# A change to a kernel

A Trainium2 kernel in Tile. Each change is traced through the code before it is run; then its result is given, and at the end why.

## The inputs

From the reference program:

~~~python
D_MODEL = 2048
BATCH = 1
SEQ = 512
DEPTH = 1
CHUNK = 64
PLE_DIM = 256
EPS = 1e-6
ATT_HEAD_DIM = 64
ATT_WIDTH = D_MODEL // 2
ATT_HEADS = ATT_WIDTH // ATT_HEAD_DIM
BAND_CHUNKS = 9
MAX_REL_DIST = 256
GLA_HEADS = 4
GLA_WIDTH = D_MODEL // 2
GLA_DV = GLA_WIDTH // GLA_HEADS
GLA_KEY_WIDTH = GLA_WIDTH // 2
GLA_DK = GLA_KEY_WIDTH // GLA_HEADS
GLA_GATE_RANK = 16
GLA_GATE_TAU = 16.0
MIX_WIDTH = ATT_WIDTH + GLA_WIDTH
IN_SPLITS = (ATT_WIDTH, ATT_WIDTH, ATT_WIDTH,
             GLA_KEY_WIDTH, GLA_KEY_WIDTH,
             GLA_WIDTH, GLA_WIDTH,
             GLA_GATE_RANK)
IN_PROJ_WIDTH = sum(IN_SPLITS)
D_FF = 5632
CONV_WIDTH = 3
kernel_name = "hybrid_chunked_attn_gla_convffn_ple"
_drawn_inputs = setup_inputs
def setup_inputs(seed: int = 0) -> dict:
    key = jax.random.key(seed)
    ks = jax.random.split(key, 20)
    f32 = jnp.float32
    def nrm(k, shape, scale):
        return jax.random.normal(k, shape, f32) * scale
    def gain(k, shape):
        return 1.0 + 0.05 * jax.random.normal(k, shape, f32)
    return {
        "x": nrm(ks[0], (BATCH, SEQ, D_MODEL), 1.0),
        "p": nrm(ks[1], (DEPTH, BATCH, SEQ, PLE_DIM), 1.0),
        "norm_mix_w": gain(ks[2], (DEPTH, D_MODEL)),
        "w_in": nrm(ks[3], (DEPTH, D_MODEL, IN_PROJ_WIDTH), D_MODEL ** -0.5),
        "att_rel_bias": nrm(ks[4], (DEPTH, ATT_HEADS, 2 * MAX_REL_DIST + 1), 0.3),
        "w_gla_gate_up": nrm(ks[5], (DEPTH, GLA_GATE_RANK, GLA_KEY_WIDTH), GLA_GATE_RANK ** -0.5),
        "b_gla_gate": nrm(ks[6], (DEPTH, GLA_KEY_WIDTH), 0.5),
        "gla_norm_w": gain(ks[7], (DEPTH, GLA_DV)),
        "w_out": nrm(ks[8], (DEPTH, MIX_WIDTH, D_MODEL), MIX_WIDTH ** -0.5),
        "norm_ffn_w": gain(ks[9], (DEPTH, D_MODEL)),
        "w_ffn_up": nrm(ks[10], (DEPTH, D_MODEL, 2 * D_FF), D_MODEL ** -0.5),
        "w_ffn_conv": nrm(ks[11], (DEPTH, CONV_WIDTH, 2 * D_FF), CONV_WIDTH ** -0.5),
        "b_ffn_conv": nrm(ks[12], (DEPTH, 2 * D_FF), 0.02),
        "w_ffn_down": nrm(ks[13], (DEPTH, D_FF, D_MODEL), D_FF ** -0.5),
        "norm_ple_w": gain(ks[14], (DEPTH, D_MODEL)),
        "w_ple_gate": nrm(ks[15], (DEPTH, D_MODEL, D_MODEL), D_MODEL ** -0.5),
        "w_ple_proj": nrm(ks[16], (DEPTH, PLE_DIM, D_MODEL), PLE_DIM ** -0.5),
        "final_norm_w": gain(ks[17], (D_MODEL,)),
    }
def setup_inputs(seed=0):
    import zlib
    import numpy as np
    out = dict(_drawn_inputs(seed))
    spreads = {}
    factors = {'gla_norm_w': 2.707, 'b_ffn_conv': 4.21, 'norm_ple_w': 21.289, 'att_rel_bias': 3.219}
    for name, (base, spread) in spreads.items():
        noise = np.random.default_rng([zlib.crc32(name.encode()), seed]).standard_normal(out[name].shape)
        drawn = base * np.exp(spread * noise) if base else spread * noise
        out[name] = __import__('jax').numpy.asarray(drawn.astype(out[name].dtype))
    for name, factor in factors.items():
        out[name] = (out[name] * factor).astype(out[name].dtype)
    return out
~~~

## The kernel

This version passes the check below. Parts that the changes do not touch are left out, as marked.

~~~python
from contextlib import ExitStack
import concourse.bass as bass
import concourse.tile as tile
from concourse import mybir
from concourse.masks import make_identity
from concourse._compat import with_exitstack
F32 = mybir.dt.float32
F32R = mybir.dt.float32r
I32 = mybir.dt.int32
AF = mybir.ActivationFunctionType
ALU = mybir.AluOpType
P = 128
T = 512
D = 2048
KD = D // P
CHUNK = 64
NCH = T // CHUNK
TT = T // P
EPS = 1e-6
DFF = 5632
FB = DFF // P
CHUNKS = (16, 14, 14)
TAU = 16.0
NEG = -1.0e30
OPS = ("R11", "R21", "R22", "N1", "T3", "N2", "T4")
PRODUCTS = {"P1": ("L11", "R11", "A"), "P2": ("L12", "R21", "B"), "P6": ("S2", "N2", "A"), "P5": ("S1", "N1", "C"),
            "P7": ("S3", "T3", "A"), "P3": ("S4", "R22", "C"), "P4": ("L22", "T4", "A"),
            "PP": ("L11", None, None)}
PLAIN = ("P1", "P2", "P6", "P5", "P7", "P3", "P4")
HALVES = ("P1", "P2", "P6", "P7", "P4", "P5", "P3")
RINGS = {"wr": ("r0", "r1", "r2"), "w": ("w0", "w1", "w2")}
# ... lines 32 to 38 stand in the diff
def encoder_block(ctx: ExitStack, tc: tile.TileContext, A, out):
    nc = tc.nc
    PSUM = bass.MemoryType.PSUM
    cp = ctx.enter_context(tc.tile_pool(name="const", bufs=1))
    tp = ctx.enter_context(tc.tile_pool(name="tmp", bufs=1))
    pg = ctx.enter_context(tc.tile_pool(name="pages", bufs=1))
    dp = ctx.enter_context(tc.tile_pool(name="dram", bufs=1, space=bass.MemoryType.DRAM))
    pctx = ExitStack()
    pm = pctx.enter_context(tc.tile_pool(name="pm", bufs=4, space=PSUM))
    pa = pctx.enter_context(tc.tile_pool(name="pa", bufs=4, space=PSUM))
    class InOrder:
        def __init__(self, engine):
            self.engine, self.on = engine, False
        def __getattr__(self, name):
            f = getattr(self.engine, name)
            def call(*args, **kw):
                ins = f(*args, **kw)
                if self.on:
# ... lines 57 to 83 left out
    def page(ring, name, dt=F32, shape=(P, 1024)):
        tags = rings[ring]
        i = counts.get(ring, 0)
        counts[ring] = i + 1
        tag = tags[i % len(tags)]
        return page_pool(tag).tile(list(shape), dt, tag=tag, name=name)
    late = []
    def page_pool(tag):
        return late[0] if tag in LATE else pg
# ... lines 93 to 97 left out
    def wtile(src, name, parts=1, between=None):
        n = src.shape[1]
        raw = page("wr", name + "_r")
        both = page("w", name + "_s", F32R, SPLIT)
        hi, lo = both[:, 48:1072], both[:, 1072:2096]
        w = n // parts
        for i in range(parts):
# ... lines 105 to 107 left out
            nc.sync.dma_start(raw[:, c], src[:, c])
# ... lines 109 to 111 left out
    def split(dst, src):
        nc.scalar.activation(dst[:, 0, :], src, AF.Copy)
        nc.vector.tensor_tensor(dst[:, 1, :], src, dst[:, 0, :].bitcast(F32), ALU.subtract)
    def split_scaled(dst, src, col):
        nc.scalar.activation(dst[:, 0, :], src, AF.Copy, scale=col)
        nc.vector.scalar_tensor_tensor(dst[:, 1, :], src, col, dst[:, 0, :].bitcast(F32), ALU.mult, ALU.subtract)
    def sq_acc(src, first, cl=slice(0, T)):
        if first:
            act.activation(acc[:, cl], src, AF.Square)
        else:
            s = tp.tile([P, T], F32, tag="sq", name="sq")[:, cl]
            act.activation(s, src, AF.Square)
            vec.tensor_tensor(acc[:, cl], acc[:, cl], s, ALU.add)
    def rstd_tok(parts, n, dst):
        nt = parts[0].shape[1] // P
        ms = psum_aux("ms")
        for t in range(nt):
            for i, sumsq in enumerate(parts):
# ... lines 130 to 171 left out
    def place(kt, half):
        t = first[kt // 4] if half and kt < 8 else front.x["R11" if kt < 8 else "R22" if half else "R21", kt % 8 // 4]
# ... lines 174 to 182 left out
    def vproj(src, c, evict, begins=False, between=None):
        ps = [psum_mm(f"v{c}_{t}") for t in range(TT)]
        for kp in range(KD // 2):
            xs = []
            if begins and kp > 0:
                xs.append(load_input(2 * kp))
            hi, lo = wtile(src[c, kp], f"wv{c}_{kp}", 2 if begins and kp < 2 else 1,
                           (lambda: xs.append(load_input(0))) if begins and kp == 0 else None)
            if begins:
                xs.append(load_input(2 * kp + 1))
                sq_acc(xs[0], kp == 0)
                sq_acc(xs[1], False)
                if kp == KD // 2 - 1:
                    first_stats()
            if between is not None:
                between(kp)
            for j in range(2):
                kt = 2 * kp + j
                wh = hi[:, j * T:(j + 1) * T]
                wl = lo[:, j * T:(j + 1) * T]
                for t in range(TT):
                    x = place(kt, t // 2)
                    sl = slice(t % 2 * P, t % 2 * P + P)
                    nc.tensor.matmul(ps[t], x[:, 0, sl], wh, start=kt == 0, stop=False)
                    nc.tensor.matmul(ps[t], x[:, 0, sl], wl, start=False, stop=False)
                    nc.tensor.matmul(ps[t], x[:, 1, sl], wh, start=False, stop=kt == KD - 1)
        for t in range(TT):
            evict(t, ps[t])
    def first_stats():
        rstd_tok([acc], D, rtok)
        nc.scalar.activation(rb, rstd_bc(rtok), AF.Copy)
    xa, xb = [], []
    def scratch(name, shape):
        return dp.tile(list(shape), F32, name=name)
# ... lines 217 to 232 stand in the diff
        vec.tensor_tensor(ops["T3"], b1, a1, ALU.subtract)
        store("T3")
        vec.scalar_tensor_tensor(ops["N2"], ops["N1"], -1.0, b1, ALU.mult, ALU.subtract)
        store("N2")
        vec.scalar_tensor_tensor(ops["T4"], ops["N2"], -1.0, b0, ALU.mult, ALU.subtract)
        store("T4")
        return ops
    X_TAGS = [(op, g) for op in ("R11", "R21", "N2", "N1", "T3", "R22", "T4") for g in range(2)]
    def xtile(op, g, name, dt=F32R):
        pool = xa[0] if X_TAGS.index((op, g)) < 6 else xb[0]
        return pool.tile([P, 2, 1024], dt, tag=f"{op}{g}", name=name)
    mixd = operand_scratch("mix", 8)
    ppd = scratch("ppd", (8, 2, P, T))
    nbank = [0]
    aux_tags = ["b4", "b5", "b6", "b7"]
    def aux_bank(name):
        nbank[0] += 1
        return pp_.tile([P, T], F32, tag=aux_tags[nbank[0] % len(aux_tags)], name=name)
    class Stage:
        def __init__(self, name, units, kb, xd, weights, after, sums, edge, last=PLAIN, begin=None, begin_at=0,
                     chained=False, pace=None, late=(), single=False, groups=None, head=None):
            head = head or edge
            self.name, self.kb, self.xd, self.weights, self.after = name, kb, xd, weights, after
            self.begin, self.begin_at, self.pace, self.late = begin, begin_at, pace, late
            self.chained, self.tail, self.quarter = chained, [None, None], None
            self.n = (4, kb - 4 - 2 * chained)
            self.x = {}
            n = len(units)
            self.units = [Unit(self, u, last if i >= n - 2 else PLAIN, head if i < 2 else edge if i >= n - 2 else sums)
                          for i, u in enumerate(units)]
            for i in range(n):
                self.units[i].pos = i
            if single:
                self.groups = [[self.units[i] for i in g] for g in groups or [(i,) for i in range(n)]]
                return
            self.units[0].first = True
            for i in range(2):
                self.units[i].head = i
                self.units[n - 2 + i].last = i
            self.groups = [self.units[:2]] + [[u] for u in self.units[2:-2]] + [self.units[-2:]]
        def load(self, op, g):
# ... lines 274 to 276 left out
            nc.sync.dma_start(t[:, 1, :w].bitcast(F32), self.xd[op, g][:, :w])
        def split(self, op, g, body=True, tails=(0, 1)):
# ... lines 279 to 284 left out
            if self.chained and g == 1:
                for i in tails:
                    c, src = slice(512 + 256 * i, 768 + 256 * i), self.tail[i][op]
                    act.activation(t[:, 0, c], src, AF.Copy)
                    vec.tensor_tensor(t[:, 1, c], src, t[:, 0, c].bitcast(F32), ALU.subtract)
    NEEDS = {"own": ("L11", "L12", "S1", "S3", "L22"), "dma": ("L11", "L12", "S1", "S2*", "S3", "L22"), "dve": ("L11", "L12", "L21", "L22", "S1*", "S2*"),
             "mem": ("L11", "L12", "S2", "S1", "S3", "S4", "L22"),
             "s3": ("L11", "L12", "L21", "L22", "S1*", "S2*")}
    class Unit:
        def __init__(self, stage, u, order, sums):
            self.stage, self.u, self.order, self.sums = stage, u, order, sums
            self.first, self.head, self.last = False, None, None
            self.w, self.tag = {}, {}
            self.kind, self.lead = None, self
            if sums == "mem":
                self.uses = {name: 1 for name in NEEDS["mem"]}
# ... lines 301 to 314 left out
    def memory_sums(unit):
        n = unit.stage.kb * P
        w = lambda q: unit.stage.weights(unit.u, q)
        for q in ("S1", "S2", "S3", "S4"):
            in_memory[unit, q] = dp.tile([P, n], F32, name=f"{unit.stage.name}{unit.u}{q}")
        S = lambda q: in_memory[unit, q]
        def first(q, src):
            tc.keep_in_program_order(nc.sync.dma_start(S(q), src, max_dma_last_dim=n))
        def added(q, src):
            tc.keep_in_program_order(nc.gpsimd.dma_start(S(q), src, accum_op=ALU.add, max_dma_last_dim=n))
        return [lambda: first("S1", w("L21")), lambda: added("S1", w("L22")), lambda: first("S3", w("L21")),
                lambda: first("S2", S("S1")), lambda: added("S2", w("L11")), lambda: added("S3", w("L11")),
                lambda: first("S4", S("S2")), lambda: added("S4", w("L12"))]
    def retire(tag):
        if tag in free:
            free.remove(tag)
        else:
            retired.append(tag)
    def release(tag):
        if tag in retired:
            retired.remove(tag)
        else:
            free.append(tag)
            issue()
    def raw_page(unit, name):
        unit.tag[name] = free.pop(0)
        t = page_pool(unit.tag[name]).tile([P, 1024], F32, tag=unit.tag[name], name=name.lower())
        unit.w[name] = t
# ... lines 343 to 346 left out
    def issue():
        kept, i = 0, 0
        while i < len(wanted):
# ... lines 350 to 359 left out
            src = lambda q: unit.stage.weights(unit.u, q)
            if name[0] == "L" or unit.sums == "mem":
                src = src if name[0] == "L" else lambda q: in_memory[unit, q]
                d = nc.sync.dma_start(t, src(name))
                if unit.stage is stages[-1] and unit.last is not None:
                    tc.keep_in_program_order(d)
            else:
                nc.sync.dma_start(t, src("L21"))
                nc.gpsimd.dma_start(t, src("L22" if name == "S1" else "L11"), accum_op=ALU.add)
# ... lines 369 to 405 left out
    def prep_high(i, own=None):
        if i >= len(steps):
            return None
        unit, prod = steps[i]
# ... lines 410 to 412 left out
        if prod == unit.order[0] and unit.sums not in ("own", "dma", "mem"):
# ... lines 414 to 422 left out
        key = name if unit.sums == "mem" else key
# ... lines 424 to 426 left out
        else:
            both = page("w", "wsplit", F32R, SPLIT)
            at = SHIFT.get(unit.kind, 3)
            hi, lo = both[:, at:at + 1024], both[:, at + 1024:at + 2048]
        act.activation(hi[:, :n], raw[:, :n], AF.Copy)
        unit.w[prod] = hi, lo
# ... lines 433 to 438 left out
    banks = [f"b{i}" for i in range(3)]
# ... lines 440 to 442 left out
    def product(unit, prod, between={}):
# ... lines 444 to 463 left out
    def value_product(unit, op, t, hi, lo, fresh):
        for j in range(2):
            begin = fresh and j == 0
            kw = {} if begin else {"skip_group_check": True}
            for p in range(3):
                for k in range(4):
                    x = unit.stage.x[op, unit.half][:, p % 2, k * 256 + j * P:k * 256 + j * P + P]
                    w = (hi, hi, lo)[p][:, k * 256:k * 256 + 256]
                    ten.matmul(t[:, j * 256:j * 256 + 256], x, w, start=begin and p == k == 0, stop=p == 2 and k == 3, **kw)
    def value_collect(unit, prod):
# ... lines 474 to 478 left out
        if unit.lead.left[b] == 0:
            banks.append(tag)
        quarter, sign = QUARTERS[prod]
        s, h = int(quarter[1]) - 1, int(quarter[2]) - 1
        if h not in unit.pages:
            unit.pages[h] = page("x" if h else "u", "vo").rearrange("p (j f) -> p j f", j=2)
        for j in range(2):
            dst, src = unit.pages[h][:, j, s * 256:s * 256 + 256], t[:, j * 256:j * 256 + 256]
            r = (rtok if sign > 0 else gla["minus"])[:, 2 * h + j:2 * h + j + 1]
            if quarter not in unit.have:
                act.activation(dst, src, AF.Copy, scale=r)
            else:
                vec.scalar_tensor_tensor(dst, src, r, dst, ALU.mult, ALU.add)
# ... lines 492 to 494 left out
    def collect(unit, prod):
# ... lines 496 to 503 left out
        if unit.left[b] == 0:
            banks.append(tag)
        if unit.o is None:
            unit.o = page("u", "u").rearrange("p (s t) -> p s t", s=2)
# ... lines 508 to 519 left out
    streams = [x_in] + [scratch(f"x{i}d", (8, P, 2, T)) for i in range(1, 4)]
    h2d, h3d = operand_scratch("h2", 8), operand_scratch("h3", 8)
    gd = [operand_scratch(f"g{i}", n // 2) for i, n in enumerate(CHUNKS)]
    x3d = scratch("x3d", (8, P, 2, T))
    def load_x(src, unit):
        unit.xs = page("c", "xs").rearrange("p (s t) -> p s t", s=2)
        nc.sync.dma_start(unit.xs, src[unit.u])
# ... lines 527 to 529 left out
    def squares(unit, at, c=slice(0, T)):
        def square(s):
            if unit.first and s == 0:
                act.activation(acc[:, c], unit.xs[:, s, c], AF.Square)
            else:
                sqt[unit, s] = tp.tile([P, T], F32, tag="sq", name="sq")[:, c]
                act.activation(sqt[unit, s], unit.xs[:, s, c], AF.Square)
        def add(s):
            if (unit, s) in sqt:
                vec.tensor_tensor(acc[:, c], acc[:, c], sqt[unit, s], ALU.add)
        return [(at + i, k, lambda f=f, s=s: f(s)) for i, k, f, s in ((0, 2, square, 0), (1, 1, add, 0), (1, 2, square, 1),
                                                                      (2, 1, add, 1))]
# ... lines 542 to 546 left out
    def last_quarter(nxt, col):
        def quarter(unit, name):
            m, s, h = unit.u, int(name[1]) - 1, int(name[2]) - 1
            c = slice(256 * h, 256 * h + 256)
            a0, a1, b0, b1 = (unit.o[:, i // 2, 256 * (i % 2):256 * (i % 2) + 256] for i in range(4))
            if name == "C11":
                t = page("x", "tp").rearrange("p (o t) -> p o t", o=4)
                nxt().tail[unit.last] = dict(R11=a0, R21=b0, R22=b1, N1=t[:, 0, :], T3=t[:, 1, :], N2=t[:, 2, :], T4=t[:, 3, :])
            t = nxt().tail[unit.last]
            def add():
                vec.tensor_tensor(unit.xs[:, s, c], unit.o[:, s, c], unit.xs[:, s, c], ALU.add)
            def scale():
                act.activation(unit.o[:, s, c], unit.xs[:, s, c], AF.Copy, scale=col[:, m + 8 * s:m + 8 * s + 1])
            def parts():
                if name == "C12":
                    vec.tensor_tensor(t["N1"], a0, a1, ALU.subtract)
                    vec.scalar_tensor_tensor(t["N2"], t["N1"], -1.0, b1, ALU.mult, ALU.subtract)
                    vec.tensor_tensor(t["T3"], b1, a1, ALU.subtract)
                if name == "C21":
                    vec.scalar_tensor_tensor(t["T4"], t["N2"], -1.0, b0, ALU.mult, ALU.subtract)
            agenda[now[0] + 1] += [(1, add), (2, scale)]
            agenda[now[0] + 2].append((1, parts))
        return quarter
    def after_norm(dst, xd, col):
        def after(unit):
# ... lines 572 to 578 stand in the diff
    rb2 = rb[:, None, :].broadcast_to([P, 2, T])
    held = {}
    def after_up(unit):
        f = unit.u
        def scale():
            vec.tensor_tensor(unit.o, unit.o, rb2, ALU.mult)
            unit.c = page("c", "cv").rearrange("p (s t) -> p s t", s=2)
        def tap(s, j):
            blk = s * FB + f
            u, c = unit.o[:, s, :], unit.c[:, s, :]
            if j == 2:
                act.activation(c, u, AF.Identity, scale=cw[:, blk, 2:3], bias=cw[:, blk, 3:4])
            else:
                d = 2 - j
                vec.scalar_tensor_tensor(c[:, d:], u[:, :T - d], cw[:, blk, j:j + 1], c[:, d:], ALU.mult, ALU.add)
        def gate():
            g = unit.c[:, 1, :]
            vec.tensor_tensor(g, unit.c[:, 0, :], g, ALU.mult)
        def join():
            ci, k, second = unit.slot
            if second:
                store_pair(gd[ci], k, held[0], unit.c[:, 1, :])
            else:
                held[0] = unit.c[:, 1, :]
        if unit.pos - len(unit.stage.units) in unit.stage.late:
            return [(0, 1, scale), (1, 1, lambda: [tap(0, 2), tap(1, 2)]), (2, 1, lambda: [tap(0, 1), tap(0, 0)]),
                    (3, 1, lambda: act.activation(unit.c[:, 0, :], unit.c[:, 0, :], AF.Gelu_apprx_tanh)),
                    (3, 3, lambda: [tap(1, 1), tap(1, 0)]), (4, 1, gate), (5, 1, join)]
        return [(0, 1, scale), (0, 2, lambda: [tap(0, 2), tap(1, 2)]), (1, 1, lambda: [tap(0, 1), tap(0, 0)]),
                (1, 2, lambda: act.activation(unit.c[:, 0, :], unit.c[:, 0, :], AF.Gelu_apprx_tanh)),
                (2, 1, lambda: [tap(1, 1), tap(1, 0)]), (3, 1, gate), (4, 1, join)]
    def load_gate(unit):
        load_x(streams[3], unit)
        unit.pp = page("x", "ppl").rearrange("p (s t) -> p s t", s=2)
        nc.sync.dma_start(unit.pp, ppd[unit.u].rearrange("s p t -> p s t"))
    def after_gate(unit):
        o, xs = unit.o, unit.xs
        return [(0, 1, lambda: vec.tensor_tensor(o, o, rb2, ALU.mult)),
                (0, 2, lambda: act.activation(o, o, AF.Sigmoid)),
                (1, 1, lambda: vec.tensor_tensor(o, o, unit.pp, ALU.mult)),
                (2, 1, lambda: vec.tensor_tensor(xs, xs, o, ALU.add)),
                (3, 3, lambda: weighted(nfin, unit)),
# ... lines 621 to 627 stand in the diff
            for second in range(2):
                f = f0 + k + second * n // 2
                order.append(f)
                slots[f] = (ci, k, second)
        f0 += n
    stages.append(Stage("up", order, 8, h2d, lambda f, q: A["w_up"][f + FB * (q[1] == "2"), int(q[2]) - 1], after_up,
                        "own", "own", chained=True, pace=(22, 5.8), late={-3: 2, -2: 6, -1: 12}, head="mem"))
    stages[0].quarter = last_quarter(lambda: stages[4], nffn)
    for u in stages[1].units:
        u.slot = slots[u.u]
    vad, ond = scratch("vad", (8, P, TT, P)), scratch("ond", (4, P, 2, T))
    vgd = scratch("vgd", (4, P, TT, 256))
    ps_ = []
    def product3(po, hi, lo, x, first, last):
        ten.matmul(po, hi, x[:, 0, :], start=first, stop=False)
        ten.matmul(po, hi, x[:, 1, :], start=False, stop=False)
        ten.matmul(po, lo, x[:, 0, :], start=False, stop=last)
    def embedding(unit):
        hi, lo = unit.w["PP"]
        for i in range(4):
            if i % 2 == 0:
                tag = PP_PAGES[2 * unit.u + i // 2]
                o = page_pool(tag).tile([P, 1024], F32, tag=tag, name="pp_o").rearrange("p (s t) -> p s t", s=2)
# ... lines 651 to 661 left out
    def attend(unit):
        b, M = unit.u, {}
# ... lines 664 to 666 left out
        def load_e():
            if not bias:
                bias.append(pg.tile([P, 2, T], F32, tag="r7", name="bias"))
# ... lines 670 to 693 left out
        def scores(h):
            for s in range(2):
                psc = M["psc", s, h] = psum_aux("psc")
                for i, qt in enumerate(TILES[h]):
# ... lines 698 to 702 left out
        def soft(h):
            t, at = tile_("sc", 1024, bufs=2), 0
            for s in range(2):
                for i, qt in enumerate(TILES[h]):
                    n = P * (qt + 1)
                    sc = M["sc", s, qt] = t[:, at:at + n]
                    mx = M["mx", s, qt] = tile_("mx", 4, bufs=8)
                    at += n
# ... lines 711 to 720 left out
        def turn(h):
            for s in range(2):
                ptr = M["ptr", s] = psum_aux("ptr")
                for i, qt in enumerate(TILES[h]):
# ... lines 725 to 731 left out
        def values(h):
            if h == 0:
                M["y"] = pp_.tile([P, T], F32, tag="b3", name="py")
            for i, qt in enumerate(TILES[h]):
                for kt in range(qt + 1):
                    for s in range(2):
                        o = (2 * i + kt) * P
                        ten.matmul(M["y"][s * 64:(s + 1) * 64, qt * P:(qt + 1) * P], M["V"][:, kt, s * 64:(s + 1) * 64],
                                   M["PT"][:, s, o:o + P], start=kt == 0, stop=kt == qt)
        def result():
            if b % 2 == 0:
                ypair[:] = [page("c", "yp").rearrange("p (s t) -> p s t", s=2)]
            act.activation(ypair[0][:, b % 2, :], M["y"], AF.Copy)
        items = [(1, 1, lambda: vec.tensor_tensor(o, o, rb2, ALU.mult)), (2, 0, load_e), (2, 2, high), (3, 1, low), (4, 1, mask), (5, 0, load_v), (11, 1, result)]
        if b % 2:
            items.append((12, 1, lambda: store_pair(mixd, b // 2, ypair[0][:, 0, :], ypair[0][:, 1, :])) if b < 7 else
                         (12, 6, lambda: tails.__setitem__(0, store_pair(None, 0, ypair[0][:, 0, :], ypair[0][:, 1, :]))))
        for h in range(3):
            items += [(t + h, k, lambda f=f, h=h: f(h)) for t, k, f in (
                (5, 6, scores), (6, 1, soft), (7, 1, normal), (7, 5, turn), (8, 1, evict), (8, 4, values))]
        return items
# ... lines 753 to 766 stand in the diff
                (1 if g < 2 else 0, 1.5, lambda: act.activation(unit.o, unit.o, AF.Silu))] + (
                    [(4, 1, times), (5, 1, pair)] if g < 2 else [(1, 1, times), (1, 3, pair)] if g == 2 else
                    [(0, 3, times), (0, 4, pair)])
    gla = {}
    def gt(name, tag, cols=T):
        return gla["pool"].tile([P, cols], F32, tag=tag, name=name)
    def gla_constants():
        gla["minus"] = gt("minus", "minus", TT)
        vec.tensor_scalar(gla["minus"], rtok, -1.0, None, ALU.mult)
        gla["reset"] = reset = gt("reset", "reset")
        nc.gpsimd.memset(reset, 1.0)
        nc.gpsimd.memset(reset.rearrange("p (c j) -> p c j", j=CHUNK)[:, :, 0:1], 0.0)
        gla["causal"] = causal = gla["pool"].tile([P, P], I32, name="causal")
        nc.gpsimd.memset(causal, 1)
        nc.gpsimd.affine_select(causal, causal, pattern=[[1, P]], compare_op=ALU.is_ge, fill=0, base=0, channel_multiplier=-1)
        gla["at"] = gt("attnT", "attnT")
        nc.gpsimd.memset(gla["at"], 0.0)
        gla["up"] = gt("up2", "up2")[0:32]
        nc.sync.dma_start(gla["up"], A["gate_up"])
    by_chunk = lambda x: x.rearrange("p (c j) -> p c j", j=CHUNK)
    def gla_head(unit):
        hd, M = unit.u - 16, {}
# ... lines 789 to 825 left out
        def gates_begin():
            i = base[unit]
            for t, k, f in ((0, 0, load_v), (0, 6, logits), (1, 2, softplus), (1, 3, least), (2, 2, logs), (3, 1, sums),
                            (4, 1, powers), (4, 3, falls), (6, 1, decays)):
                agenda[i + t].append((k, f))
# ... lines 831 to 858 left out
        def masked():
            vec.copy_predicated(gla["at"].rearrange("p (t j) -> p t j", j=P),
# ... lines 861 to 872 left out
        def outputs(vb):
            po = M["po", vb] = psum_aux("po")
            for t in range(TT):
                sl = slice(t * P, (t + 1) * P)
                ten.matmul(po[:, sl], M["V"][:, t, vb * P:vb * P + P], gla["at"][:, sl], start=True, stop=t == 0)
                if t > 0:
                    ten.matmul(po[:, sl], M["S"][t][:, vb * P:(vb + 1) * P], M["eb"][:, sl], start=False, stop=True)
        def evict(vb):
            if vb == 0:
                M["o"] = (page("x", "og") if hd == 3 else pg.tile([P, 1024], F32, tag="r7", name="og")).rearrange("p (v t) -> p v t", v=2)
# ... lines 883 to 905 left out
        unit.early = gates_begin
# ... lines 907 to 931 left out
    front = Stage("in", [0, 1, 2, 3, 4, 5, 6, 7, 10, 11], 8, None, front_weights, front_after, "dma", "dma", single=True)
    linear.x = front.x
    for u in linear.units:
        if u.u >= 20:
            u.kind, u.half, u.c = "v", u.u % 2, (u.u - 20) // 2
            u.pages = {}
            if u.half:
                u.lead = linear.units[u.pos - 1]
                u.banks = u.lead.banks
    embed = Stage("pp", [0, 1, 2, 3], 8, None, lambda u, q: A["w_ple_proj"][u], lambda u: [], "dma", "dma", single=True)
    for u in embed.units:
        u.order, u.uses, u.made, u.kind = ("PP",), dict(L11=1), set(), "pp"
    mids = streams[1:3] + [scratch("x2d_", (8, P, 2, T)), streams[3]]
    for ci, n in enumerate(CHUNKS):
        stages.append(Stage(f"dn{ci}", list(range(8)), n // 2, gd[ci], blk2(A[f"w_dn{ci}"]),
                            after_add(mids[ci + 1]) if ci < 2 else after_norm(streams[3], h3d, nple),
                            "dve", "own", begin=lambda u, s=mids[ci]: load_x(s, u), begin_at=0 if ci else 8, late={}, head="own" if ci == 1 else "mem"))
    stages.append(Stage("pg", list(range(8)), 8, h3d, blk2(A["w_ple_gate"]), after_gate, "own", "own", last=HALVES,
                        begin=load_gate, begin_at=9, chained=True, pace=(15, 5.3), late={}, head="mem"))
    stages[4].quarter = last_quarter(lambda: stages[8], nple)
# ... lines 952 to 958 stand in the diff
    for st in stages:
        for group in st.groups:
            base[group[0]] = base[group[-1]] = len(steps)
            steps += [(u, p) for p in group[0].order for u in group]
            for u in group:
# ... lines 964 to 970 stand in the diff
        i0 = base[a.units[-1]]
        for n, p in enumerate(PLAIN):
            op = PRODUCTS[p][1]
            for g in range(2):
                start = 2 * n + 2 + g
                if g and b.chained:
                    start = max(start, 5)
                at = 2 * n + (11 if g else 8)
                if g and b.chained and op in ("R21", "T4"):
                    at = max(at, 14 if op == "R21" else 15)
                agenda[i0 + start].append((0, lambda b=b, op=op, g=g: b.load(op, g)))
                agenda[i0 + at].append((3, lambda b=b, op=op, g=g: b.split(op, g)))
    for st in (linear, front):
        for u in st.units:
            if 16 <= u.u < 20:
                items = gla_head(u)
# ... lines 987 to 993 stand in the diff
        for g in range(2):
            kept = (op, g) == ("T3", 1)
            agenda[i0 + (13 if kept else n + 1 + g)].append((0, lambda op=op, g=g: wo.load(op, g)))
# ... lines 997 to 1003 stand in the diff
        return raw
    def embedding_split(raw, t):
        ps_[:] = [t.rearrange("p h (k t) -> p k h t", k=2)]
        act.activation(t[:, 0, :], raw, AF.Copy)
        vec.tensor_tensor(t[:, 1, :], raw, t[:, 0, :].bitcast(F32), ALU.subtract)
    raws = {}
    agenda[i0 + 2].append((0, lambda: raws.update(p=embedding_load(pg.tile([P, 1024], F32, tag="r7", name="pT")))))
    agenda[i0 + 5].append((1, lambda: embedding_split(raws["p"], xtile("T3", 1, "ps"))))
    def attention_done():
        actx.close()
        late.append(ctx.enter_context(tc.tile_pool(name="late", bufs=1, side="right", reuse_waits="tile")))
        use_rings(BACK_RINGS)
        banks.append("b3")
        free.extend(("r6", "r7", "r8"))
        issue()
        nc.sync.dma_start(cw, A["conv"])
# ... lines 1020 to 1028 stand in the diff
    for st in stages:
        for group in st.groups:
            for n, u in enumerate(group):
                if st.begin:
                    wait = st.begin_at + 9 * n * (st.name == "dn0") if u.head is not None else 2 * n * (u.last is not None)
                    if st.pace and len(group) == 1:
                        wait = int(st.pace[0] + st.pace[1] * u.pos) - 5 - base[u] + base[st.units[0]]
                    if st.name == "dn0" and u.pos == 2:
                        wait = 5
                    agenda[base[u] + n + wait].append((0, lambda u=u: u.stage.begin(u)))
    EARLY = {-10: (-3, "R21", 1), -7: (-2, "N2", 0), -6: (-1, "N2", 1)}
    x3 = {}
    half = P * D * 2
    out_lo = out[:half // 2].rearrange("(m p s t) -> m p s t", m=4, p=P, s=2)
    out_turned = {0: out[half // 2:half].rearrange("(j t q f) -> j q t f", j=2, t=P, q=2),
                  256: out[half:].rearrange("(j t q f) -> j q t f", j=2, t=P, q=4)}
    lo_half, hi_half = slice(0, 256), slice(256, T)
    def reload(i):
# ... lines 1047 to 1054 left out
    def spare(name):
        tag = free.pop(0)
        return page_pool(tag).tile([P, 1024], F32, tag=tag, name=name)
# ... lines 1058 to 1067 left out
        if unit not in sq_page:
# ... lines 1069 to 1071 left out
    for n in range(3):
        agenda[end + 7 + n].append((0, lambda n=n: reload(n)))
# ... lines 1074 to 1105 left out
        elif i == 14:
            act.activation(rb, norm["pb"], AF.Copy)
    def norm_root():
        norm["w"] = rstd_begin(norm["ms"])
    filler(ctx.enter_context(tc.tile_pool(name="shim", bufs=1, side="right")), 24, "shim")
    xa.append(ctx.enter_context(tc.tile_pool(name="xa", bufs=1, side="right")))
    xb.append(ctx.enter_context(tc.tile_pool(name="xb", bufs=1)))
    for op, g in X_TAGS:
        front.x[op, g] = xtile(op, g, f"in_{op}{g}")
    def operand_sums(k):
        pair = pairs[k]
        for s in range(2):
            nc.scalar.activation(pair[:, s, :], pair[:, s, :], AF.Copy, scale=nmix[:, k + 8 * s:k + 8 * s + 1])
        a0, a1, b0, b1 = (pair[:, i // 2, 256 * (i % 2):256 * (i % 2) + 256] for i in range(4))
        v = nc.vector
        v.tensor_tensor(a0, a0, a1, ALU.subtract)
        v.tensor_tensor(a1, b1, a1, ALU.subtract)
        v.scalar_tensor_tensor(b1, a0, -1.0, b1, ALU.mult, ALU.subtract)
# ... lines 1124 to 1131 stand in the diff
    with tc.tile_pool(name="first", bufs=1, side="right") as fp:
        first = [fp.tile([P, 2, 1024], F32R, name=f"first{g}") for g in range(2)]
        squared = fp.tile([P, 64], F32, name="squared")[:, :TT]
        for c in range(2):
            def evict(t, ps, c=c):
                v = fp.tile([P, T], F32, tag=f"v{t}", name="vo")
                if c == t == 0:
                    nc.vector.tensor_tensor(squared, rtok, rtok, ALU.mult)
                nc.scalar.activation(v, ps, AF.Copy, scale=squared[:, t:t + 1])
                nc.sync.dma_start(vgd[2 * c:2 * c + 2, :, t].rearrange("b p v -> p b v"), v.rearrange("p (b v) -> p b v", b=2))
            vproj(A["w_v_g"], c, evict, c == 0, operand_step if c else None)
        gl = page("wr", "wgate_r")
        nc.sync.dma_start(gl[:, :256], A["w_gate"])
        glh = page("w", "glh", F32R, SPLIT)
        nc.scalar.activation(glh[:, KD * 32:KD * 32 + 96], ones[:, 0:96], AF.Copy, scale=0.0)
        gl3 = gl[:, :256].rearrange("p (k r) -> p k r", r=16)
        g3 = glh[:, :KD * 32].rearrange("p (k r) -> p k r", r=32)
        nc.scalar.activation(g3[:, :, 0:16], gl3, AF.Copy)
# ... lines 1150 to 1162 left out
    free.extend(("c0", "r0", "r1", "r2"))
# ... lines 1164 to 1167 left out
    pp_ = ctx.enter_context(tc.tile_pool(name="banks", bufs=1, space=PSUM, reuse_waits="tile"))
# ... lines 1169 to 1171 left out
    def open_attention():
        gctx.close()
        att.append(actx.enter_context(tc.tile_pool(name="att", bufs=1, side="right", reuse_waits="tile")))
    agenda[base[front.units[0]] + 9].append((1.5, open_attention))
    agenda[base[linear.units[-1]]].append((0, lambda: retire("c0")))
    use_rings(FRONT_RINGS)
    counts["u"] = 1
    for e in (vec, act, ten):
        e.on = True
    for i, (unit, prod) in enumerate(steps[:-4]):
        st = unit.stage
        now[0] = i
        todo = sorted(agenda[i], key=lambda x: x[0])
# ... lines 1185 to 1196 left out
        if st.chained and st is not wo:
            norm_step(i - base[st.units[0]])
# ... lines 1199 to 1202 left out
        if i == len(steps) - 5:
            add_gated(units[-2], both, lo_half)
        collect(unit, prod)
        if i == len(steps) - 5:
            make_square(units[-2], both, lo_half)
        if st.chained and st is not wo and unit.head is not None and i == base[unit] + 11:
            norm_root()
        if st is stages[-1] and unit.last is not None:
            if prod == "P4":
                times_norm(unit, both, lo_half)
        elif prod == unit.order[-1]:
            begin = i + 1
            if st.pace:
                begin = max(begin, base[st.units[0]] + int(st.pace[0] + st.pace[1] * unit.pos))
            if unit.pos - len(st.units) in st.late:
                begin += st.late[unit.pos - len(st.units)]
            for at, k, f in st.after(unit):
                agenda[begin + at].append((k, f))
    def sum_tokens(ms, parts):
        for t in range(2):
            for n, q in enumerate(parts):
# ... lines 1224 to 1243 left out
    u6, u7 = units[-2:]
# ... lines 1245 to 1264 left out
    dg, r0 = root[:, 0:256], root[:, 256:512]
# ... lines 1266 to 1294 left out
        t = turned[c, q, j] = pp_.tile([P, T], F32, tag=tag, name="turned")
        for i in range(4):
            x = x3[q % 2 * 4 + i][:, q // 2, c + j * P:c + j * P + P]
            ten.transpose(t[:, i * P:(i + 1) * P], x, ident)
    outs = []
    def leave(c, q, j, engine):
        if len(outs) % 2 == 0:
            outs.append(spare("turned").rearrange("p (j f) -> p j f", j=2))
            o = outs[-1][:, 0]
        else:
            o = outs[-1][:, 1]
            outs.append(None)
        r = by_token[c][:, j:j + 1]
        if engine is vec:
            vec.tensor_scalar(o, turned[c, q, j], r, None, ALU.mult)
        else:
            act.activation(o, turned[c, q, j], AF.Copy, scale=r)
        nc.sync.dma_start(out_turned[c][j, q if c else q // 2], o)
# ... lines 1313 to 1320 stand in the diff
    square = sq_page[u7][:, 0, hi]
    vec.tensor_tensor(square, u7.xs[:, 0, hi], u7.xs[:, 0, hi], ALU.mult)
    weigh_part(u6, (0,), hi)
    ms1, ms2 = psum_aux("ms"), psum_aux("ms")
    sum_tokens(ms1, [acc[:, hi], sq(u6, 1, hi), sq(u7, 1, hi), sq(u6, 0, hi)])
    turn(256, 0, 0, tags[4])
    sum_tokens(ms2, [square])
    turn(256, 0, 1, tags[5])
    turn(256, 2, 0, tags[0])
    finish(3)
    by_token[256] = token_root(ms1, "root1", ms2)
# ... lines 1332 to 1338 stand in the diff
    for c, q, j, engine in ((256, 0, 0, act), (256, 0, 1, vec), (256, 2, 0, vec), (0, 3, 1, vec), (256, 2, 1, act)):
        leave(c, q, j, engine)
    turn(256, 1, 1, tags[3])
    for c, q, j, engine in ((256, 3, 0, vec), (256, 3, 1, act), (256, 1, 0, vec), (256, 1, 1, act)):
        leave(c, q, j, engine)
def _blocks(w):
    import numpy as np
    k, m = w.shape
    return np.ascontiguousarray(w.reshape(k // 1024, 8, P, m // P, P).transpose(3, 0, 2, 1, 4).reshape(m // P, k // 1024, P, 1024))
def _vblocks(w):
    import numpy as np
    return np.ascontiguousarray(w.reshape(KD // 2, 2, P, 2, T).transpose(3, 0, 2, 1, 4).reshape(2, KD // 2, P, 1024))
def _layout(x, p, norm_mix_w, w_in, att_rel_bias, w_gla_gate_up, b_gla_gate, gla_norm_w,
            w_out, norm_ffn_w, w_ffn_up, w_ffn_conv, b_ffn_conv, w_ffn_down,
            norm_ple_w, w_ple_gate, w_ple_proj, final_norm_w):
    import numpy as np
    c = np.ascontiguousarray
    cols = lambda v: c(v.reshape(-1, P).T)
# ... lines 1357 to 1374 left out
    for ci, n in enumerate(CHUNKS):
# ... lines 1376 to 1400 left out
~~~

## The check

Each version is built for the chip and then run in the instruction-level simulator with its race detector on. The run must end, and the outputs must be finite and agree with the reference within bounds. A version can fail by a data race, a semaphore race, a deadlock, NaN or inf, wrong values, a read of memory that it has not written, or a refusal by the build. The simulator fills memory that was never written with NaN and refuses most reads of bytes that still belong to an earlier tile. Tile gives a tile its slot at its first write; tiles of one tag take their slots in the order in which the code first writes them, while other ready work may be reordered; a deadlock over slots is found when the kernel is built. The race detector takes semaphore waits and drains, with what follows from them, as order. Queue order serves between TensorE's matmuls and transposes, except in the row-tile case below; on another engine it does not order a compute instruction's write after an earlier compute instruction's read, whatever the distance. It also counts as data races, when nothing orders them, two engines on one PSUM bank and 32-partition quadrant, reads included; two matmuls from different row tiles of one tiling mode into one bank and quadrant; and two Pool instructions in which different Q7 cores both read or both write the same 16 partitions, the cores being counted from each operand's start partition. A wait on an engine's compute instruction covers its earlier compute instructions. Most reads of SBUF or PSUM bytes last written under another tensor's name are refused, padding included.

## Change 1, to the kernel above

~~~diff
--- before.py
+++ after.py
@@ -32,7 +32,7 @@
 SHIFT = {"v": 32, "pp": 48}
 SPLIT = (P, 2096)
 FRONT_RINGS = {"u": ("u0", "u1"), "c": ("c0",), "x": ("r6",)}
-BACK_RINGS = {"u": ("u2", "u3", "u0", "u1"), "c": ("c1", "c2", "c0"), "x": ("x0", "x1")}
+BACK_RINGS = {"u": ("u1", "c1", "u0", "u3"), "c": ("c2", "c0", "u2"), "x": ("x0", "x1")}
 PAIR_TAGS = ("r3", "r4", "r5", "r6", "r7", "u0", "u1", "c0")
 LATE = ("c1", "x0", "x1", "u2", "u3", "c2", "r8")
 @with_exitstack
@@ -217,16 +217,16 @@
     def operand_scratch(name, kb):
         n = (min(4, kb), kb - 4)
         return {(op, g): dp.tile([P, n[g] * 256], F32, name=f"{name}_{op}{g}") for op in OPS for g in range(2)}
-    def store_operand(xd, op, k, src):
+    def store_operand(xd, op, k, src, queue=None):
         c = k % 4 * 256
-        nc.sync.dma_start(xd[op, k // 4][:, c:c + 256], src)
-    def store_pair(xd, k, a, b, t=None):
+        (queue or nc.sync).dma_start(xd[op, k // 4][:, c:c + 256], src)
+    def store_pair(xd, k, a, b, t=None, queue=None):
         t = (page("x", "tp") if t is None else t).rearrange("p (o t) -> p o t", o=4)
         a0, a1, b0, b1 = a[:, 0:256], a[:, 256:512], b[:, 0:256], b[:, 256:512]
         ops = dict(R11=a0, R21=b0, R22=b1, N1=t[:, 0, :], T3=t[:, 1, :], N2=t[:, 2, :], T4=t[:, 3, :])
         def store(*names):
             for op in names if xd else ():
-                store_operand(xd, op, k, ops[op])
+                store_operand(xd, op, k, ops[op], queue if op[0] == "R" else None)
         store("R11", "R21", "R22")
         vec.tensor_tensor(ops["N1"], a0, a1, ALU.subtract)
         store("N1")
@@ -572,7 +572,7 @@
             if unit.last is not None:
                 return [(1, 0, lambda: nc.sync.dma_start(dst[unit.u], unit.xs))] + squares(unit, 6 + unit.last * 2)
             return [(0, 1, lambda: residual(dst, unit)), (1, 2, lambda: weighted(col, unit)),
-                    (2, 1, lambda: store_pair(xd, unit.u, unit.o[:, 0, :], unit.o[:, 1, :]))] + squares(unit, 3)
+                    (2, 1, lambda: store_pair(xd, unit.u, unit.o[:, 0, :], unit.o[:, 1, :]))] + squares(unit, 3 + (unit.head == 1))
         return after
     def after_add(dst):
         return lambda unit: [({0: 2, 1: 8}.get(unit.head, 0), 1, lambda: residual(dst, unit))]
@@ -621,7 +621,7 @@
                 (4, 0, lambda: nc.sync.dma_start(x3d[unit.u], o))] + squares(unit, 2)
     blk2 = lambda w: lambda m, q: w[m + 8 * (q[1] == "2"), int(q[2]) - 1]
     stages = [Stage("wo", list(range(8)), 8, mixd, blk2(A["w_out"]), after_norm(streams[1], h2d, nffn), "s3", "dma",
-                    begin=lambda u: load_x(streams[0], u), begin_at=6, chained=True)]
+                    begin=lambda u: load_x(streams[0], u), begin_at=6, chained=True, head="mem")]
     order, f0, slots = [], 0, {}
     for ci, n in enumerate(CHUNKS):
         for k in range(n // 2):
@@ -753,14 +753,15 @@
     tails = [None, None]
     def load_heads(unit):
         g = unit.u - 8
-        unit.M = {"on": page("x" if g < 3 else "c", "on").rearrange("p (s t) -> p s t", s=2)}
+        t = page("x", "on") if g < 3 else page_pool("c1").tile([P, 1024], F32, tag="c1", name="on")
+        unit.M = {"on": t.rearrange("p (s t) -> p s t", s=2)}
         nc.sync.dma_start(unit.M["on"], ond[g])
     def after_gates(unit):
         g, M = unit.u - 8, unit.M
         def times():
             vec.tensor_tensor(unit.o, unit.o, M["on"], ALU.mult)
         def pair():
-            ops = store_pair(mixd if g < 3 else None, 3 + g, unit.o[:, 0, :], unit.o[:, 1, :])
+            ops = store_pair(mixd if g < 3 else None, 3 + g, unit.o[:, 0, :], unit.o[:, 1, :], queue=act if g < 2 else None)
             if g == 3:
                 tails[1] = ops
         return [(0, 1, lambda: vec.tensor_tensor(unit.o, unit.o, rb2, ALU.mult)),
@@ -952,7 +953,7 @@
     stages[0].tail = tails
     stages[:0] = [linear, front, embed]
     wo = stages[3]
-    PP_PAGES = ("u2", "u3", "c2", "u1", "c1", "c2", "u1", "c1")
+    PP_PAGES = ("u2", "u3", "c2", "u1", "c1", "u2", "u3", "c2")
     units = [u for st in stages for u in st.units]
     steps = []
     base = {}
@@ -964,7 +965,10 @@
                 u.paired = len(group) > 1
             need = [[(u, name) for name in (NEEDS[u.sums] if u.kind != "pp" else ("L11",))] for u in group]
             wanted += [e for es in zip(*need) for e in es]
-    MEMORY = ((lambda: 12, 6, (4,)), (lambda: base[stages[4].units[4]], 5, (5, 7, 8)))
+    MEMORY = [[(3, 1), lambda: 1, 3], [(4, 0), lambda: base[front.units[0]] + 4, 3],
+              [(4, 1), lambda: base[front.units[0]] + 28, 3]]
+    for n, (h, k) in enumerate(((5, 0), (5, 1), (7, 0), (7, 1), (8, 0), (8, 1))):
+        MEMORY.append([(h, k), lambda n=n: base[stages[4].units[4]] + 40 * n, 5])
     agenda = [[] for _ in range(len(steps) + 60)]
     now = [0]
     for a, b in zip(stages[3:], stages[4:]):
@@ -987,7 +991,7 @@
                 u.follow = lambda unit, items=items: items
                 u.early()
             elif 8 <= u.u < 12:
-                agenda[base[u] + (3, 6, 3, 6)[u.u - 8]].append((0, lambda u=u: load_heads(u)))
+                agenda[base[u] + (5, 6, 3, 6)[u.u - 8]].append((0, lambda u=u: load_heads(u)))
     i0 = base[front.units[-1]]
     for n, p in enumerate(PLAIN):
         op = PRODUCTS[p][1]
@@ -997,7 +1001,7 @@
             agenda[i0 + (15 if kept else n + 5)].append((3, lambda op=op, g=g: wo.split(op, g, True, ())))
         at = (7, 7, 8, 9, 15, 10, 11)[n]
         agenda[i0 + at].append((3.5, lambda op=op: wo.split(op, 1, False, (0,))))
-        at, k = ((8, 1), (9, 1), (10, 1), (12, 1), (15, 3.6), (14, 3), (15, 3.6))[n]
+        at, k = ((9, 1), (10, 1), (11, 1), (12, 1), (15, 3.6), (14, 3), (15, 3.6))[n]
         agenda[i0 + at].append((k, lambda op=op: wo.split(op, 1, False, (1,))))
     def embedding_load(raw):
         nc.sync.dma_start(raw.rearrange("p (k t) -> p k t", k=2), A["p"].rearrange("k p t -> p k t"))
@@ -1020,9 +1024,8 @@
     def more_banks():
         aux_tags[:] = ["b6", "b7"]
         banks.extend(("b4", "b5"))
-    for b0, gap, heads in MEMORY:
-        ops = [[op for u in stages[h].units[:2] for op in memory_sums(u)] for h in heads]
-        for n, op in enumerate(sum(ops, [])):
+    for (h, k), b0, gap in MEMORY:
+        for n, op in enumerate(memory_sums(stages[h].units[k])):
             agenda[b0() + n * gap].append((0, op))
     agenda[base[front.units[7]] + 7 + 12].append((5, attention_done))
     agenda[i0 + 11].append((0, more_banks))
@@ -1124,8 +1127,10 @@
         v.scalar_tensor_tensor(b0, b1, -1.0, b0, ALU.mult, ALU.subtract)
         for op, src in (("N2", b1), ("N1", a0), ("T3", a1), ("T4", b0)):
             split(front.x[op, k // 4][:, :, k % 4 * 256:k % 4 * 256 + 256], src)
+    early_sums = memory_sums(wo.units[0])
     def operand_step(kp):
         operand_sums(kp)
+        early_sums[kp]()
         if kp == 4:
             free.extend(("r3", "r4", "r5"))
             issue()
@@ -1313,8 +1318,9 @@
     tags = [banks.pop(0) for _ in range(6)]
     for n, (q, j) in enumerate(((1, 0), (1, 1), (3, 0), (3, 1))):
         turn(0, q, j, tags[n])
+    leave(0, 1, 0, act)
     times_norm(u7, 0, hi)
-    leave(0, 1, 0, act)
+    leave(0, 1, 1, act)
     table("sqrt_and_others")
     finish(2)
     add_gated(u7, 0, hi)
@@ -1332,7 +1338,6 @@
     weigh_part(u7, (0,), hi)
     turn(256, 2, 1, aux_tags[(nbank[0] + 1) % 2])
     turn(256, 3, 0, aux_tags[nbank[0] % 2])
-    leave(0, 1, 1, act)
     leave(0, 3, 0, act)
     turn(256, 3, 1, tags[1])
     turn(256, 1, 0, tags[2])
~~~

### Trace

1. The hunks in order.
 - `BACK_RINGS` reorders tags: u = u1,c1,u0,u3; c = c2,c0,u2; x unchanged.
 - `store_operand`/`store_pair` gain `queue`; R11, R21 and R22 stores may go out on another engine's queue.
 - `after_norm`: squares one step later for `unit.head == 1`.
 - Stage "wo" gets `head="mem"`: its first two units use in-memory sums.
 - `load_heads`: g==3 takes tag c1 directly instead of ring "c".
 - `after_gates`: `queue=act` for g<2.
 - The last three entries of `PP_PAGES` change to u2, u3, c2.
 - `MEMORY` becomes one entry per (stage, unit), with new start steps.
 - The `load_heads` step for u=8 moves from 3 to 5; wo split tails for P1, P2 and P6 move by one step.
 - `early_sums = memory_sums(wo.units[0])`, issued one per kp in `operand_step`.
 - At the end, `leave(0,1,1,act)` moves ahead of `table(...)`.

2. Stage indices. `stages` starts [wo, up]; `stages[:0] = [linear, front, embed]` gives 0 linear, 1 front, 2 embed, 3 wo, 4 up, 5..7 dn0..dn2, 8 pg. Old MEMORY covered heads 4 and (5,7,8). Stages with `head="mem"` are now wo(3), up(4), dn0(5), dn2(7) and pg(8); dn1 is "own". New entries: (3,1), (4,0), (4,1), (5,0), (5,1), (7,0), (7,1), (8,0), (8,1), with (3,0) from `early_sums`. Every mem unit is covered once. Units with i<2 take `head`, and `units[:2]` are those units.

3. Is `in_memory` filled before any load uses it? `memory_sums` creates the DRAM tiles when called. (3,1) is called in the MEMORY loop, before the step loop. `early_sums = memory_sums(wo.units[0])` stands before `with tc.tile_pool(name="first"...)`, after `wo = stages[3]`. `wo.units[0]` is bound. Does `memory_sums` return 8 ops? Listed: S1, S1+, S3, S2, S2+, S3+, S4, S4+, which is 8. `operand_step(kp)` runs for kp 0..7 since `KD // 2` = 8, and `between` is passed only for c=1. So `early_sums[0..7]` run exactly once each.

4. Order inside the sums. `first("S2", S("S1"))` reads S1 after S1's accumulate; both are DRAM tiles, so Tile tracks RAW and inserts a wait. The Trainium skill's DMA page states that an accumulate needs the earlier DMA's semaphore; Tile gives it. The accumulate goes out on `nc.gpsimd`, the queue that page requires for accumulating. `max_dma_last_dim=n` uses n = kb*P = 1024 for wo, same shape as `w_out` blocks [P,1024]. For dn0 n = 8*128 = 1024; unchanged.

5. Are (3,1)'s sums issued before its loads? Start 1, gap 3: steps 1..22. (4,0) begins at `base[front]+4`, to +25; (4,1) at +28, to +49. Front has 10 units of one group each with 7 products, so 70 steps, and wo follows embed. Loads go through `issue()` from `wanted`, gated by `free` tags in order. Linear comes first in `wanted` (V and heads units), then front's ten units at 7 loads each, then embed, then wo. Prefetch depth is the number of free pages, of order 10, so wo loads are requested late in front, long after step 22. Up's first loads come late in wo or near its start; +49 is inside front. If a load were issued before its sum, it would read unwritten DRAM. The margin is tens of steps, so no early read appears.

6. dn0 sums: base of up.units[4] + 0..35, unit 1 +40..75, (7,0) +80..115, (7,1) +120..155, (8,0) +160..195, (8,1) +200..235. Up has 44 units. With PLAIN order, seven steps per unit, it runs 308 steps; from unit 4, 280 remain. dn0's unit 1 ends at +75. dn2 starts after dn0 and dn1 (56 steps each); pg later. All precede use, and agenda length is not exceeded. Closure `n=n` is evaluated with `n` bound; the inner loop `for n, op in enumerate(memory_sums(...))` reuses n, but `b0()` has default n=n of its own. However `b0() + n * gap` uses the inner n, as intended.

7. Does "mem" fit wo's other handling? `NEEDS["mem"]` has seven names: L11, L12, S2, S1, S3, S4, L22. `self.uses` covers each once. In `issue`, `unit.sums == "mem"` loads `in_memory[unit, q]`. `prep_high` uses `key = name if unit.sums == "mem"`. wo's `order` is PLAIN for i=0,1, and the last group is "dma". The previous head was `edge`="dma", whose needs were six names. One page more per unit is drawn from `free`, with tags released as uses run out. The wanted order follows PLAIN's use order: L11, L12, S2, S1, S3, S4, L22. The order agrees with P1, P2, P6, P5, P7, P3, P4, so pages free in order and no circular hold appears.

8. Page tags. Does a tag in the rings clash with a raw weight page in `free`? The set of BACK tags is u0..u3, c0..c2, x0, x1, the same nine as before. `free` draws c0 in front, then `retire("c0")`; that retirement is at the last linear unit and is unchanged. In the back, c ring = c2, c0, u2: three, and u ring four. FRONT c ring has only c0, but linear's attend results also use "c". After `use_rings(BACK_RINGS)` at front.units[7]+19, heads g=3 used "c" → c1 first before; now c1 explicitly. Counts for rings presumably reset or continue; that line is left out.

9. Live ranges around this. PP_PAGES: embed unit 0 writes u2,u3; 1: c2,u1; 2: c1,u2; 3: u3,c2. Front's remaining users after the switch: the pair of `b == 7` and unit 9 (u=11); then embed and wo. Front unit 10's output page is `page("u")`, unit 11's as well. If counts restart, u → u1 for unit 10, c1 for unit 11? Yet `load_heads` for g=3 writes c1 at base[11]+6. Suspicion: unit 11's `unit.o` takes c1 while M["on"] is also c1. `use_rings` falls at base[units[7]]+19; unit 8 at base[7]+7 starts, and its first collect opens o there, before the switch. Unit 9 (u=11) begins at base[7]+14 and opens o at its first `collect`, also before +19. So both o's are on u0/u1 in front, and the first back `u` page goes to embed or wo.

10. So unit 11's o is front ring: counts["u"]=1 makes pages alternate u1,u0,... Unit k of front takes tag (1+k)%2: k=8 → u1, k=9 → u0. The tails hold u0 (u=11) until wo's chained splits end at i0+15. Unit 8 (u=10) on u1 is stored at about its +7+5 → base[9]+5; its ops read it. R stores from u1 on the act queue apply only to g<2, so g==2 remains sync.

11. Embed pages: u1 is used by embed unit 1's second half, after u=10 is done. The wo ring's first page is u1 (count reset) or another by residue; wo's o pages then wait on releases. g=3's "on" in c1 is written at i0+6, where i0=base[11], which is base[7]+20 against the opening of `late` at base[7]+19. `page_pool("c1")` returns `late[0]`, indexed at call time: step 20 follows step 19, so it exists. It is read by `times` at base[11]+7 +0, priority 3. Embed unit 2 writes c1 at about base[11]+9, after that reader in program order. It closes.

12. The `xs` ring: wo's `load_x` takes c2 first if reset. Embed's unit 3 writes c2 last, at base[11]+10, and stores to `ppd`. wo's begin is base+6 = base[11]+7+4+6. A tag's next tile just waits for that store. tails[0] (ypair) comes from front's "c" ring, c0, in b==7; it is held until i0+14 or so. The second c page c0 is for wo's second unit, base+1+6, after the tail 0 splits at i0+15. No cycle.

13. `queue=act`: `act` is the InOrder wrapper over scalar; `act.dma_start` is legal, as the DMA page lists ACT as an HWDGE issuer. `call` does program-order handling on the returned instruction. A DMA waiting on the act queue for vec's `times` needs only earlier work. `times` precedes `pair` by a step. No cast: dtypes are F32 both sides.

14. `load_heads` for u=8 at 5: `times` for g<2 runs at base+7+4, after. x ring in front is one page, r6: u=8's "on" at base[8]+5, its pair's "tp" at base[8]+12, u=9's "on" at base[9]+6 = base[8]+13, u=9's tp at base[9]+12, then u=10's on at base[10]+3 = base[9]+10. That last order places u=10's "on" write in r6 before u=9's `times` (at base[9]+11) reads its own "on" in r6. Is this a cycle? The load waits for `times`, which comes later in program order on vec. The steps for u=9,10 are unchanged and Tile's release covers all accessors, and vec work does not need u=10's page before. For u=8 the shift moves the load later, after attention's pages, and no use precedes it. The order u=9 on (13) after tp (12) holds.

15. The end: `leave(0,1,0)`, then `leave(0,1,1)` pair into one spare page: even count first, then odd. Before, leave(0,1,1) was also the second call unless others intervened; `finish` and `add_gated` lie between. Output pairing is the same. `by_token[0]` is needed by both leaves equally, and turned[0,1,1] is made by the loop above on tags[1]; `turn(256,3,1,tags[1])` follows later. Copy with scale works before the sqrt table.

16. `squares` shift for head 1: items at 4,5,6 versus the acc use in `norm_step` far later. `unit.first` is head 0, so acc's first write still precedes. The tail splits at (9,1),(10,1),(11,1): wo's first use of R11 tail 1 comes within wo, from base[11]+11 onwards. P1 uses R11 g=1 at step i0+11, later than 9; R21 at step 12 or 13, N2 at 15. These close, given `tails[1]` set at base[11]+7+0, priority 4.

17. Weighing: nothing found fails on the printed lines. The riskiest access is the new wo head load of `in_memory`, closed by the sums issued in `operand_step` and steps 1..22, well before wo's requests. Residual risk lies in slot cycles across the reordered rings, where ring reset and embed lines are unseen. The forecast is a pass.

Verdict before the run: it passes the check (chance of passing: 68 in 100).

### Result

The version passed the check. It also gave the right result on a Trainium2 chip.

## Why change 1 passed

A near version deadlocked:

~~~text
DeadlockException: Deadlock detected!
Tile xs_7700 (needed by I-7701, InstDMACopy from kernel.py::526) is waiting for a slot of tag 'c0' of pool 'pages' (bufs=1); all of that tag's slots are held by yp_6749.
Tile pp_o_7339 (needed by I-7347, InstActivation from kernel.py::55) is waiting for a slot of tag 'x1' of pool 'late' (bufs=1); all of that tag's slots are held by tp_7309.
Tile pp_7389 (needed by I-7390, InstMatmult from kernel.py::55) is waiting for a slot of tag 'b7' of pool 'banks' (bufs=1); all of that tag's slots are held by pp_7340.
[cut]
~~~

From that version to this one:

~~~diff
--- before.py
+++ after.py
@@ -33,5 +33,5 @@
 SPLIT = (P, 2096)
 FRONT_RINGS = {"u": ("u0", "u1"), "c": ("c0",), "x": ("r6",)}
-BACK_RINGS = {"u": ("u2", "u3", "u0", "u1"), "c": ("c1", "c2", "c0"), "x": ("x0", "x1")}
+BACK_RINGS = {"u": ("u1", "c1", "u0", "u3"), "c": ("c2", "c0", "u2"), "x": ("x0", "x1")}
 PAIR_TAGS = ("r3", "r4", "r5", "r6", "r7", "u0", "u1", "c0")
 LATE = ("c1", "x0", "x1", "u2", "u3", "c2", "r8")
@@ -754,5 +754,6 @@
     def load_heads(unit):
         g = unit.u - 8
-        unit.M = {"on": page("x" if g < 3 else "c", "on").rearrange("p (s t) -> p s t", s=2)}
+        t = page("x", "on") if g < 3 else page_pool("c1").tile([P, 1024], F32, tag="c1", name="on")
+        unit.M = {"on": t.rearrange("p (s t) -> p s t", s=2)}
         nc.sync.dma_start(unit.M["on"], ond[g])
     def after_gates(unit):
@@ -953,5 +954,5 @@
     stages[:0] = [linear, front, embed]
     wo = stages[3]
-    PP_PAGES = ("u2", "u3", "c2", "x1", "u1", "c1", "c2", "x1")
+    PP_PAGES = ("u2", "u3", "c2", "u1", "c1", "u2", "u3", "c2")
     units = [u for st in stages for u in st.units]
     steps = []
~~~

The easiest place to break is the embed stage, whose ACT evictions run while the tail pages still wait for the output projection's splits. Embed takes steps `i0 + 7` to `i0 + 10`. At `i0 + 5`, after `attention_done`, the pair of `b == 7` takes its `tp`; at `i0 + 7`, `u` = 11 takes the next one. With ring `("x0", "x1")` restarted (lines left out), these are x0 and x1. The second stays live until `wo.split` reads T3 and T4 of tail 1 at `i0 + 15`.

The near version's `PP_PAGES` had "x1" as its fourth entry, so embed unit 1 wrote it at `i0 + 8`. The message shows that pair: `pp_o_7339` needs 'x1', held by `tp_7309`. `act` keeps program order through `InOrder`, so the split that frees x1 stands behind the blocked activation.

The other two waits likely follow. `yp_6749` holds c0 until the R22 tail split at `i0 + 10`, also behind that activation, and `pp_7340` keeps b7 because its eviction is stuck.

The passing line `PP_PAGES = ("u2", "u3", "c2", "u1", "c1", "u2", "u3", "c2")` contains no x tag. The deciding rule, from the message and code: an in-order engine must not need a page whose last reader comes later on that engine.

The trace in hindsight. Steps 9, 11 and 12 decided it: embed's pages against tail lifetimes.

- Step 5, "7 loads each": `NEEDS["dma"]` has six.
- Step 8, "linear's attend results": attend serves front's units 0 to 7.
- Step 10, "its +7+5": g == 2 pairs at `(1, 3)`, so +8, `i0 + 1`. Its "end at i0+15" is the time of u = 11's `tp` page; the last tail split that reads u = 11's output page is R22 at `i0 + 14`.
- Step 12, "held until i0+14 or so": ypair's last tail split is R22 at `i0 + 10`.
- Step 14, "base[10]+3 = base[9]+10": front's eight attention units, 56 steps, lie between. Its "after attention's pages" is false too: u = 8 is in linear, which runs before those units.
- Step 16, "R21 at step 12 or 13": unit 0's P2 is 13.

Step 10's u0/u1 parity ignored linear's `page("u")` calls and rested on left-out lines, as did step 5's prefetch depth. The pass settles slot cycles and the doubt about reordered rings.

To carry over. When scratch pages of an in-order eviction are reassigned to other tags, list each tag's current holder and check that its last reader precedes the new write on that engine, tail pages kept for the next stage included.
